# A change to a kernel

A Trainium2 kernel in raw Bass. Each change is traced through the code before it is run; then its result is given, and at the end why.

## The inputs

From the reference program:

~~~python
D_MODEL = 1024
BATCH = 1
SEQ = 256
DEPTH = 2
PLE_DIM = 256
N_EVEN = (DEPTH + 1) // 2
N_ODD = DEPTH // 2
DA_HEADS = 4
DA_HEAD_DIM = 64
DA_V_DIM = 2 * DA_HEAD_DIM
DA_QK_WIDTH = DA_HEADS * 2 * DA_HEAD_DIM
DA_WIDTH = DA_HEADS * DA_V_DIM
ROPE_THETA = 500000.0
ROT_DIM = DA_HEAD_DIM // 4
Q_BLOCK = 128
SC_WIDTH = 512
SC_WIDTH_CONV = 3
EVEN_IN_WIDTH = 3 * DA_QK_WIDTH // 2 * 2 // 2 * 0 + DA_QK_WIDTH * 2 + DA_WIDTH + 3 * SC_WIDTH
GM_WIDTH = D_MODEL
GM_GROUPS = 8
GM_GROUP_CH = GM_WIDTH // GM_GROUPS
GM_CHUNK = 128
D_FF = 2816
N_EXPERTS = 8
TOP_K = 2
MOE_BLOCK = 256
RMS_EPS = 1e-6
LN_EPS = 1e-5
HEAD_DIM = 64
D_MIX = D_MODEL
N_MIXERS = 4
N_GROUP_HEADS = D_MIX // (N_MIXERS * HEAD_DIM)
QB = 128
NEG = -1e30
TINY = 1e-30
BIG = 1e9
SWA_HEADS = N_GROUP_HEADS
SWA_KV_HEADS = 2
SWA_WINDOW = 128
MLA_HEADS = N_GROUP_HEADS
MLA_Q_RANK = 3 * D_MODEL // 16
MLA_KV_RANK = D_MODEL // 8
MLA_NOPE = 64
MLA_ROPE = 32
MLA_V = 64
ROPE_THETA_2 = 10000.0
NSA_CMP_LEN = 32
def setup_inputs(seed=0):
    out = dict(first_inputs(seed))
    for name, value in second_inputs(seed + 1).items():
        if name != "x":
            out[name + "_2"] = value
    return out
def setup_inputs(seed=0):
    import zlib
    import numpy as np
    out = dict(_drawn_inputs(seed))
    spreads = {}
    factors = {'ln_ple': 3.44,
     'c_ln_b': 4.944,
     'norm_mix_g_2': 8.0,
     'norm_mlp_g_2': 4.542,
     'b_ada_2': 2.674,
     'swa_sinks_2': 28.112,
     'mla_q_norm_g_2': 8.0,
     'mla_kv_norm_g_2': 8.0,
     'nsa_cmp_pos_k_2': 8.0,
     'nsa_cmp_pos_v_2': 31.15,
     'nsa_cmp_k_w1_2': 4.334,
     'nsa_cmp_k_w2_2': 4.198,
     'final_norm_g_2': 8.293}
    for name, (base, spread) in spreads.items():
        noise = np.random.default_rng([zlib.crc32(name.encode()), seed]).standard_normal(out[name].shape)
        drawn = base * np.exp(spread * noise) if base else spread * noise
        out[name] = jnp.asarray(drawn.astype(out[name].dtype))
    for name, factor in factors.items():
        out[name] = (out[name] * factor).astype(out[name].dtype)
    return out
~~~

## The kernel

This version passes the check below. Parts that the changes do not touch are left out, as marked.

~~~python
import math
from contextlib import ExitStack
import numpy as np
import concourse.bass as bass
from concourse import mybir
F32 = mybir.dt.float32
F32R = mybir.dt.float32r
I32 = mybir.dt.int32
U32 = mybir.dt.uint32
ALU = mybir.AluOpType
ACT = mybir.ActivationFunctionType
AX = mybir.AxisListType
P = 128
D = 1024
S = 256
KT = D // P
QB = S // P
BANK = 512
SLOT = 2048
HALF = SLOT // 2
RING = 6
PAIRS = 3
MOE_PAIRS = 4
F1 = 2816
NE = 8
J1 = F1 // 256
# ... lines 27 to 42 left out
IN_BANK = (0, 1, 2, 3, 2, 3, 2)
# ... lines 44 to 51 left out
W_PLE0 = W_FFN0 + 3 * J1
W_CIN = W_PLE0 + 5
W_COUT = W_CIN + 8
W_MOE = W_COUT + 4
W_PLE1 = W_MOE + 3 * J1 * NE
# ... lines 57 to 60 left out
ADA_SLOTS = 24
COLUMNS = 4 * KT
def stream_order():
# ... lines 64 to 66 left out
    for n in range(SLOTS):
        if n in hosts:
            host, first, put = hosts[n], n, 0
# ... lines 70 to 86 left out
        out.insert(0, ORDER[q][1])
    return out
# ... lines 89 to 94 stand in the diff
        held[b] = m
    return buffer, before
BUFFER, BEFORE = buffers_of_halves()
def reach(done):
# ... lines 99 to 105 left out
def down_slot(s):
    return W_MOE + (3 * s + 4 if s < STEPS - 1 else 3 * s + 2)
# ... lines 108 to 129 left out
RAW = (2, 3, 5)
# ... lines 131 to 150 left out
def build(nc, a, out):
    stream, consts, pos, c_in_row, lam_in, ln_rows, w_s, sinks, bada_rows, fin_row, x_in = (
        a[n] for n in ("stream", "consts", "pos", "c", "lam", "ln_rows", "w_s", "sinks", "bada_rows", "fin_row", "x"))
    with ExitStack() as ctx:
        def sb(name, shape, dt=F32):
            return ctx.enter_context(nc.sbuf_tensor(name, shape, dt))
        def sem(name):
            return ctx.enter_context(nc.semaphore(name))
        ps = ctx.enter_context(nc.psum_tensor("ps", [P, 8, BANK], F32))
# ... lines 160 to 162 left out
        x_hi = sb("x_hi", [P, KT, S], F32R)
        x_lo = sb("x_lo", [P, KT, S], F32R)
        h_hi = sb("h_hi", [P, 2, BANK], F32R)
        h_lo = sb("h_lo", [P, 2, BANK], F32R)
        resid = sb("resid", [P, QB, D])
        xT = sb("xT", [P, KT, S])
        rows = sb("rows", [P, QB, D])
        ff = sb("ff", [P, 3, BANK])
        arena = sb("arena", [P, 8192])
        grow = sb("grow", [P, 2, D])
        con = sb("con", [P, NCOLS])
        ones = sb("ones", [P, P])
# ... lines 175 to 177 left out
        csilu = sb("csilu", [P, KT])
# ... lines 179 to 204 left out
        hidc = sb("hidc", [P, 2, 16])
# ... lines 206 to 211 stand in the diff
        ident = col("ident")
# ... lines 213 to 244 left out
        acc_gates = arena[:, 6144:8192]
        acc = acc_gates.rearrange("p (a n) -> p a n", a=2)
        top_at = (nc.sbuf_usable_end - 2 * 4 * KT * P) // 64 * 64
# ... lines 248 to 250 left out
        w_hi3 = nc.alloc_sbuf_tensor_at("w_hi3", [P, HALF], F32R, offset=score_at)
        w_lo3 = nc.alloc_sbuf_tensor_at("w_lo3", [P, HALF], F32R, offset=score_at + 4 * HALF)
        y_hi = nc.alloc_sbuf_tensor_at("y_hi", [P, D], F32R, offset=top_at)
        y_lo = nc.alloc_sbuf_tensor_at("y_lo", [P, D], F32R, offset=top_at + 4 * D)
# ... lines 255 to 261 stand in the diff
        def half_buffer(m):
            b = BUFFER[m]
            return (w_hi[:, b, :], w_lo[:, b, :]) if b < PAIRS else (w_hi3[:, :], w_lo3[:, :])
        def bank(b, n=1):
# ... lines 266 to 269 left out
        half_done = sem("half_done")
# ... lines 271 to 277 left out
        bada_in = sem("bada_in")
# ... lines 279 to 286 left out
        first_rows = sem("first_rows")
        half_rows = sem("half_rows")
# ... lines 289 to 315 left out
        ple_split = sem("ple_split")
        bias_clear = sem("bias_clear")
        folded = sem("folded")
# ... lines 319 to 321 left out
        gates_summed = sem("gates_summed")
        gates_kept = sem("gates_kept")
        resid_ready = sem("resid_ready")
# ... lines 325 to 330 stand in the diff
        gated = sem("gated")
# ... lines 332 to 348 left out
        tokens_merged = sem("tokens_merged")
# ... lines 350 to 358 left out
                self.selT_kept = sem(name + "selT_kept")
# ... lines 360 to 395 left out
        moe = Pass("moe_", 0, landed, hi_ready, lo_ready, half_done, W_MOE)
        second_pass = Pass("more_", 1, more_landed, more_hi, more_lo, more_done, 0)
        EH = 2 * 3 * J1
# ... lines 399 to 405 stand in the diff
        def fitting(eng):
# ... lines 407 to 414 left out
        def _(sp):
            sp.dma_start(resid[:, :, :], x_in.rearrange("(b p) n -> p b n", p=P)).then_inc(resid_in, 16)
            def refill(start, end):
                for q in range(start, end):
                    if q >= RING:
                        kind, n = ORDER[q - RING]
                        sp.wait_ge({"work": lo_ready, "ada": folded}[kind], 2 * (n + 1))
# ... lines 422 to 432 left out
            for t in range(QB):
                sp.wait_ge(out_ready, t + 1)
                sp.dma_start(out[t * P:(t + 1) * P, :], rows[:, t, :]).then_inc(out_done, 16)
            sp.wait_ge(out_done, 16 * QB)
        @block.tensor
        def _(pe):
            def half_slot(m, shape):
                pe.wait_ge(lo_ready, m + 1)
                return [w.rearrange("p (k n) -> p k n", k=shape) for w in half_buffer(m)]
# ... lines 442 to 446 left out
            def keep_warm(n, b):
# ... lines 448 to 454 stand in the diff
                    return pe.transpose(at, (resid if k == 6 or k in RAW else rows)[:, t, c], ident)
                def scaled(n):
                    if k in RAW:
                        pe.wait_ge(resid_ready, 4 * (k - 1) + n + (n == 3 or k != 5))
# ... lines 459 to 471 stand in the diff
                            turn(0, late)
                        if k not in RAW:
                            scaled(3)
                    last = turn(1, f)
                    if f % 2:
                        last.then_inc(rowsT_ready, 1)
                unsplit[0] = KT * NORM_AT[k]
            def x_tile(k):
                if unsplit[0] is not None:
                    pe.wait_ge(normed, unsplit[0] + k + 1)
                    if k == KT - 1:
                        unsplit[0] = None
            def feature_tile(m, b, i):
# ... lines 485 to 489 left out
                last.then_inc(half_done, 1)
# ... lines 491 to 496 left out
            row_end = [None]
            def row_tile(m, lhs, b0, start, stop):
                w = half_slot(m, 1)
                for t in range(QB):
                    row_part(w, t, lhs, b0, start, stop)
                    if t == 1:
                        row_end[0].then_inc(half_done, 1)
            def row_part(w, t, lhs, b0, start, stop):
                for h in range(2):
                    row_end[0] = product(ps[:, b0 + 2 * t + h, :], [v[:, t * P:(t + 1) * P] for v in lhs],
                                            [v[:, 0, h * BANK:(h + 1) * BANK] for v in w], start, stop)
# ... lines 508 to 517 left out
            def last_rows(m, lhs, b0, start, ready=None):
                w = []
                for n in range(len(lhs)):
                    if n == 1 and ready is not None:
                        pe.wait_ge(hid_ready, ready)
                    w.append(half_slot(m + n, 1))
                    row_part(w[n], 0, lhs[n], b0, start and n == 0, n == len(lhs) - 1)
                row_end[0].then_inc(first_rows, 1)
                second_rows(w, lhs, b0, start)
            def cat_of_heads(v, k):
                return v[:, k // 2, k % 2 * S:(k % 2 + 1) * S]
            def row_product(n0, b0, branch=False, at_four=None):
                whole = KT - 3 if branch else KT
                for k in range(whole):
                    if k == 4 and at_four is not None:
                        at_four()
                    x_tile(k)
                    lhs = (x_hi[:, k, :], x_lo[:, k, :])
                    if at_four is not None and k < 4:
                        lhs = (cat_of_heads(h_hi, k), cat_of_heads(h_lo, k))
                    row_tile(2 * n0 + k, lhs, b0, k == 0, k == KT - 1)
                if branch:
                    last_rows(2 * n0 + whole, [(x_hi[:, k, :], x_lo[:, k, :]) for k in range(whole, KT)], b0, False)
# ... lines 541 to 656 left out
            def swiglu(n0):
# ... lines 658 to 660 left out
                for j in range(J1 + 1):
                    if j < J1:
                        up(n, [2 * (j % 2), 2 * (j % 2) + 1], j, ready)
                        n += 2
# ... lines 665 to 673 stand in the diff
            rowsT(0)
# ... lines 675 to 707 left out
            pe.wait_ge(catT_kept, 2)
# ... lines 709 to 725 stand in the diff
                pe.wait_ge(vn_ready, t + 1)
# ... lines 727 to 818 left out
            def moe_turn(s):
# ... lines 820 to 823 left out
                last.then_inc(moe.hidT_ready, 1)
            def moe_down(s):
                e, j = s // J1, s % J1
                pe.wait_ge(moe.hidT_lo, s + 1)
                if j == 0 and e >= 1:
                    pe.wait_ge(moe.y_kept, 2 * e)
                for kk in range(2):
# ... lines 831 to 835 left out
                    last.then_inc(half_done, 1)
            def moe_scatter():
                pe.wait_ge(moe.selT_kept, 1)
                for h in range(2):
# ... lines 840 to 846 stand in the diff
            def moe_step(s):
                e, j = s // J1, s % J1
                n, c0 = up_slot(s), P * (e % 2)
                if j == 0:
                    pe.wait_ge(moe.gathered_lo, 2 * e + 2)
                if s >= 2:
                    pe.wait_ge(moe.hid_ready, s - 1)
# ... lines 854 to 857 left out
                if e == NE - 1 and j == 5:
                    pe.wait_ge(moe.sel_ready, 2)
                    for t in range(QB):
                        last = pe.transpose(ps[:, 3, t * P:(t + 1) * P], sel[:, t, :], ident)
                    last.then_inc(moe.selT_ready, 1)
# ... lines 863 to 873 left out
            def expert(w, turn_, x):
# ... lines 875 to 922 left out
                pe.wait_ge(w.selT_kept, e(1, 1))
# ... lines 924 to 929 left out
            keep_warm(4, 2)
            gather(moe, 1)
            for s in range(STEPS):
# ... lines 933 to 957 stand in the diff
                        if i == 0 and t >= 4:
                            pe.wait_ge(projT_kept, job0 + t - 1)
# ... lines 960 to 967 stand in the diff
                pe.matmul(ps[:, 6, 0:S], ones[:, :], scratch[:, 0:S], start=True, stop=True)
                for k, r in enumerate((P, 64)):
                    last = pe.matmul(ps[:, 6, S:2 * S], ones[0:r, :], scratch[0:r, (k + 1) * S:(k + 2) * S],
# ... lines 971 to 1125 left out
        def _(dve):
            steps = [0]
            def link(ins):
                steps[0] += 1
                ins.then_inc(dve_step, 1)
                dve.wait_ge(dve_step, steps[0])
            split_at, split_end = [0], [2 * W_PLE1]
            def fold(slot):
                l, q = slot // ADA_SLOTS, PLACE["ada", slot]
                dve.wait_ge(landed[q % RING], 16 * (q // RING + 1))
                for h in range(2):
                    i = 2 * (slot % ADA_SLOTS) + h
                    src = ring[:, q % RING, h * HALF:(h + 1) * HALF]
                    if i < COLUMNS:
                        if i == 0:
                            dve.wait_ge(c_ready, l + 1)
                        elif i >= 2:
                            dve.wait_ge(folded, 2 * ADA_SLOTS * l + i - 1)
                        ins = dve.tensor_tensor_reduce(out=dots[:, i % 2, :], in0=src, in1=c_row, scale=1.0, scalar=0.0,
                                                       op0=ALU.mult, op1=ALU.add, accum_out=ada_sums[:, i:i + 1])
                    else:
                        k, part = (i - COLUMNS) // 2, i % 2
                        if k == 0:
# ... lines 1149 to 1156 stand in the diff
                    if m % 2 == 0:
                        for slot in ada_before(m // 2):
                            fold(slot)
                    dve.wait_ge(hi_ready, m + 1)
                    a = m % 2 * HALF
                    hi, lo = half_buffer(m)
                    q = PLACE["work", m // 2]
                    dve.tensor_tensor(lo, ring[:, q % RING, a:a + HALF], hi.bitcast(F32), ALU.subtract)\
                        .then_inc(lo_ready, 1)
                    split_at[0] = m + 1
            def slots_done(n):
                split_to(reach(2 * n))
                dve.wait_ge(half_done, 2 * n)
            def split(hi, lo, src):
                link(dve.tensor_copy(hi, src))
                return dve.tensor_tensor(lo, src, hi.bitcast(F32), ALU.subtract)
            roots = [0]
            def root(src, n, scale, eps):
                dve.tensor_scalar(stat[:, 0:n], src, scale, eps, ALU.mult, ALU.add).then_inc(root_asked, 1)
# ... lines 1176 to 1205 left out
            def scale(k, t):
# ... lines 1207 to 1210 left out
                else:
                    r = stat[:, 2 * t + 1:2 * t + 2] if k == 6 else stat[:, t:t + 1]
                    src, dst = (rows, resid) if k == 6 else (resid, rows)
# ... lines 1214 to 1223 left out
            def norm(k, gain, shift=None, next_half=None, before=None, between=None, early=False):
                if next_half is not None:
                    split_to(next_half + 1)
                if not early and k not in RAW:
                    ask_root(k, 1)
                if before is not None:
                    before()
                if k not in RAW:
                    scale(k, 1)
                if between is not None:
                    between()
                def modulate(f):
                    dve.wait_ge(rowsT_ready, 4 * k + f // 2 + 1)
                    dve.tensor_scalar(xT[:, f, :], ps[:, 4 + f // 2, (f % 2) * S:(f % 2 + 1) * S], gain[:, f:f + 1],
                                      shift[:, f:f + 1], ALU.mult, ALU.add).then_inc(gained, 1)
                turns = {0: (0, 1), 2: (4,), 3: (5,)} if shift is not None else {}
                for f in range(KT):
                    for ahead_ in turns.get(f, ()):
                        modulate(ahead_)
                    dve.wait_ge(normed_hi, KT * NORM_AT[k] + (f + 1 if shift is not None else f // 2 * 2 + 2))
                    hi = x_hi[:, f, :].bitcast(F32)
                    if shift is not None:
                        if f in OWN_TILES:
                            dve.wait_ge(gained, GAINED_AT[k] + OWN_TILES.index(f) + 1)
                        else:
                            dve.wait_ge(modulated, 4 * (k - 6) + ACT_TILES.index(f) + 1)
                        ins = dve.tensor_tensor(x_lo[:, f, :], xT[:, f, :], hi, ALU.subtract)
                    else:
                        ins = dve.scalar_tensor_tensor(out=x_lo[:, f, :], in0=ps[:, 4 + f // 2, (f % 2) * S:(f % 2 + 1) * S],
                                                       scalar=gain[:, f:f + 1], in1=hi, op0=ALU.mult, op1=ALU.subtract)
# ... lines 1254 to 1261 stand in the diff
            def add_branch(k, end, gate=None, b0=4):
                split_to(2 * end)
                branches[0] += 1
                def add(t, c):
                    src = bank(b0 + 2 * t, 2)[:, c]
                    if gate is not None:
                        link(dve.tensor_tensor(rows[:, t, c], src, gate[:, c], ALU.mult))
                        src = rows[:, t, c]
                    return dve.tensor_tensor(resid[:, t, c], resid[:, t, c], src, ALU.add)
                dve.wait_ge(first_rows, branches[0])
                add(0, slice(0, D)).then_inc(resid_ready, 2)
                dve.wait_ge(half_rows, branches[0])
                add(1, slice(0, BANK)).then_inc(resid_ready, 1)
                if k not in RAW and k != 4:
                    ask_root(k, 0)
                dve.wait_ge(half_done, 2 * end)
                add(1, slice(BANK, D)).then_inc(resid_ready, 1)
# ... lines 1279 to 1283 left out
            def attention_parts(layer):
                groups = attention_groups(layer)
                base = GROUP_BASE[0 if layer is None else layer + 1]
                def soften(i):
# ... lines 1288 to 1290 left out
                    src = bank(score_bank(layer, i), 2).rearrange("p (u k) -> p u k", u=4)[:, :, 0:kw]
# ... lines 1292 to 1319 left out
                def finish(i):
# ... lines 1321 to 1327 left out
                    src = ps[:, mix_bank(layer, g), 0:4 * w].rearrange("p (u n) -> p u n", u=4)
# ... lines 1329 to 1374 left out
            def keep_heads(gain):
                for t in range(QB):
                    dve.wait_ge(catT_hi, t + 1)
                    hi, lo = (v[:, :, :].rearrange("p a (b s) -> p (a b) s", b=2)[:, :, t * P:(t + 1) * P]
# ... lines 1379 to 1388 left out
            def keep_cat(count, before, gain=None):
                for n in range(count):
# ... lines 1391 to 1393 left out
                    src = ps[:, 4 + 2 * t + h, :].rearrange("p (f s) -> p f s", f=4)
                    hi = x_hi[at].bitcast(F32)
# ... lines 1396 to 1401 left out
            def first_heads(before):
                for t in range(QB):
                    dve.wait_ge(catT_hi, before + t + 1)
                    hi, lo = (v.rearrange("p (a b) s -> p a b s", b=2)[:, 0:4:3, :, t * P:(t + 1) * P]
# ... lines 1406 to 1408 left out
            def two_heads(f0, b, before):
                dve.wait_ge(catT_hi, before + 1)
                hi, lo = (v[:, f0:f0 + 2, :].rearrange("p f (t s) -> p t f s", t=2) for v in (x_hi, x_lo))
# ... lines 1412 to 1539 left out
            split(x_hi[:, 4:8, :], x_lo[:, 4:8, :], zh).then_inc(conv_ready, 1)
            dve.wait_ge(csilu_ready, 1)
            add_branch(1, W_OUT0 + 4)
            norm(1, gain(1), next_half=2 * (W_OUT0 + 4))
# ... lines 1544 to 1567 stand in the diff
                            dve.wait_ge(resid_ready, 4 * (k - 1) + 2 * t + 2)
                            last(t)
                        if (t, half) == (1, 0) and k not in RAW:
                            ask_root(k, 0)
                if k not in RAW:
                    scale(k, 0)
# ... lines 1574 to 1738 left out
            def expert(w, turn, x, at):
# ... lines 1740 to 1748 left out
                def lo(j):
# ... lines 1750 to 1753 left out
                for j in range(J1):
# ... lines 1755 to 1758 left out
                    dve.wait_ge(w.act_ready, e(J1, j + 1))
# ... lines 1760 to 1773 left out
            select(moe, 0)
            weigh()
            take(moe, [1, 2])
# ... lines 1777 to 1782 stand in the diff
            def gain_finals(t):
                dve.wait_ge(fin_in, 16)
# ... lines 1785 to 1797 stand in the diff
                        moe_merge(h, t).then_inc(resid_ready, 1)
                embedding()
# ... lines 1800 to 1802 left out
            with dve.Else():
                split_y(NE - 1)
                for h in range(2):
                    for t in range(QB):
# ... lines 1807 to 1813 stand in the diff
            for l in range(2):
                n0 = W_BLK + l * B_ALL
                if l == 0:
                    norm(6, modg[:, 0, :], ada[:, 0:8], next_half=2 * n0)
# ... lines 1818 to 1937 left out
        def _(act):
            steps = [0]
            def link(ins):
                steps[0] += 1
                ins.then_inc(act_step, 1)
                act.wait_ge(act_step, steps[0])
            split_at, split_end = [0], [2 * W_PLE1]
            def split_to(m_end):
                for m in range(split_at[0], min(m_end, split_end[0])):
                    q, a = PLACE["work", m // 2], m % 2 * HALF
                    act.wait_ge(landed[q % RING], 16 * (q // RING + 1))
                    if BEFORE[m] >= 0:
                        act.wait_ge(half_done, BEFORE[m] + 1)
                    act.activation(half_buffer(m)[0], ring[:, q % RING, a:a + HALF], ACT.Copy).then_inc(hi_ready, 1)
                    split_at[0] = m + 1
            def slots_done(n):
                split_to(reach(2 * n))
                act.wait_ge(half_done, 2 * n)
# ... lines 1956 to 1984 left out
            def norm_hi(k, splits=None, between=None):
                if k not in RAW:
                    square_rows(k, splits)
                elif splits is not None:
                    split_to(splits + PAIRS)
                if between is not None:
                    between()
                if k not in RAW and splits is not None:
                    split_to(splits + 2)
                def tile_(f):
                    act.wait_ge(rowsT_ready, 4 * k + f // 2 + 1)
                    return ps[:, 4 + f // 2, (f % 2) * S:(f % 2 + 1) * S]
                def modulate(f):
                    i = (k - 6) % 2
                    act.activation(xT[:, f, :], tile_(f), ACT.Identity, scale=modg[:, i, f:f + 1],
                                   bias=ada[:, 16 * i + f:16 * i + f + 1]).then_inc(modulated, 1)
                if k >= 6:
                    act.wait_ge(modg_ready, k - 5)
                turns = {0: 2, 2: 3, 4: 6, 6: 7}
                for f in range(KT):
                    if k < 6:
                        ins = act.activation(x_hi[:, f, :], tile_(f), ACT.Copy, scale=col("gain", 8 * k + f, 1))
                    else:
                        if f in turns:
                            modulate(turns[f])
                        if f in OWN_TILES:
                            act.wait_ge(gained, GAINED_AT[k] + OWN_TILES.index(f) + 1)
                        else:
                            act.wait_ge(modulated, 4 * (k - 6) + ACT_TILES.index(f) + 1)
                        ins = act.activation(x_hi[:, f, :], xT[:, f, :], ACT.Copy)
                    ins.then_inc(normed_hi, 1)
                if k in RAW:
                    square_rows(k)
# ... lines 2018 to 2030 left out
            def keep_input(n0, s):
                slots_done(n0 + IN_AT[s] + 1)
                src = ps[:, IN_BANK[s], :].rearrange("p (a s) -> p a s", a=2)
# ... lines 2034 to 2107 left out
            act.activation(v1.rearrange("p b n -> p (b n)"), bank(0, 2), ACT.Copy).then_inc(vrows_kept, 1)
# ... lines 2109 to 2122 left out
            keep_gate_tile(4)
            split_to(reach(2 * (W_BCH + 5)))
# ... lines 2125 to 2131 stand in the diff
                act.dma_start(c_row, c_in_row.partition_broadcast(P)).then_inc(c_in, 16)
            def activate_c(l):
                act.wait_ge(c_in, 16 * (l + 1))
                act.activation(c_row, c_row, ACT.Silu).then_inc(c_ready, 1)
            ask_c()
            for j in range(J1):
# ... lines 2138 to 2148 stand in the diff
                    act.wait_ge(gates_summed, 4 * l + n + 1)
                    if (l, n) == (1, 2):
# ... lines 2151 to 2158 stand in the diff
            act.dma_start(ln_g, ln_rows[0].partition_broadcast(P)).then_inc(ln_in, 16)
            act.dma_start(ln_b, ln_rows[1].partition_broadcast(P)).then_inc(ln_in, 16)
# ... lines 2161 to 2168 left out
            def keep_gated(t):
                for half in range(2):
                    act.wait_ge(catT_ready, 2 + 2 * t + half + 1)
                    act.activation(x_hi[:, 4 * half:4 * half + 4, t * P:(t + 1) * P],
                                   ps[:, 2 * t + half, :].rearrange("p (f s) -> p f s", f=4), ACT.Copy).then_inc(catT_hi, 1)
            u0 = 2 * (W_CIN + 4)
            split_to(reach(u0 - 1))
            act.wait_ge(half_done, u0)
# ... lines 2177 to 2215 left out
            def moe_hi(s):
                act.wait_ge(moe.hidT_ready, s + 1)
# ... lines 2218 to 2224 stand in the diff
                for h in range(2):
                    act.activation(to[:, h * BANK:(h + 1) * BANK], ps[:, 4 + h, :], ACT.Copy).then_inc(moe.y_kept, 1)
            def moe_step(s):
# ... lines 2228 to 2234 left out
                slots_done(n + 2)
# ... lines 2236 to 2242 stand in the diff
                take(w, [1, 2])
# ... lines 2244 to 2247 left out
            def expert(w, turn, x, at):
                def e(per, plus):
                    return turn * (2 * per) + (x * per + plus)
                def ahead(halves):
                    for m in range(at[0], min(x * EH + halves + PAIRS, BODY)):
# ... lines 2253 to 2255 left out
                        if m >= PAIRS:
                            act.wait_ge(w.done, turn * BODY + (2 * w.first + m + 1 - PAIRS))
# ... lines 2258 to 2260 left out
                def done(halves):
# ... lines 2262 to 2264 left out
                def hi(j):
                    act.wait_ge(w.hidT_ready, e(J1, j + 1))
                    c = 256 * (j % 2)
                    act.activation(h_hi[:, j % 2, 0:256], ps[:, 2, c:c + 256], ACT.Copy).then_inc(w.hidT_hi, 1)
                for j in range(J1):
# ... lines 2270 to 2274 left out
                    if j == 2:
                        act.wait_ge(w.selT_ready, e(1, 1))
                        act.activation(selT.rearrange("p b s -> p (b s)"), ps[:, 3, 0:256], ACT.Copy)\
                            .then_inc(w.selT_kept, 1)
# ... lines 2279 to 2285 left out
            take(moe, [1, 2])
# ... lines 2287 to 2297 stand in the diff
            counts = (steps, split_at, split_end)
# ... lines 2299 to 2305 stand in the diff
            for v, n in zip(counts, at_branch):
                v[:] = n
            with act.Else():
                keep_y(NE - 1)
                more_experts(second_pass)
                embedding()
            assert at_joint == [list(v) for v in counts], (at_joint, counts)
# ... lines 2313 to 2321 stand in the diff
                keep_input(n0, 2)
                slots_done(n0 + B_V + 2)
                act.activation(v2.rearrange("p b n -> p (b n)"), bank(4, 2), ACT.Copy).then_inc(vrows_kept, 1)
# ... lines 2325 to 2331 left out
                def keep_queries():
                    act.wait_ge(half_done, h0 + 2 * B_SMALL + 1)
                    act.activation(qm.rearrange("p h s -> p (h s)"), bank(2, 2), ACT.Copy).then_inc(mlaheads_kept, 1)
# ... lines 2335 to 2338 left out
                def keep_values():
                    act.wait_ge(half_done, h0 + 2 * B_SMALL + 2)
# ... lines 2341 to 2405 left out
        def _(pool):
# ... lines 2407 to 2416 left out
                root(w, w)
# ... lines 2418 to 2427 stand in the diff
            pool.affine_select(out=ws, in_=ws, pattern=[[0, 8], [1, P]], compare_op=ALU.is_ge, fill=0.0,
# ... lines 2429 to 2439 left out
            for e in range(1, NE):
                if e >= 2:
                    pool.wait_ge(moe.gather_ready, 2 * e)
                pool.dma_start(x_slots, x_store[e * P:(e + 1) * P, :]).then_inc(x_slots_in, 16)
                if e >= 2:
                    pool.wait_ge(moe.y_kept, 2 * (e - 1))
# ... lines 2446 to 2467 left out
def row_slots(w):
    return [row_tiles(w[j:j + 256], 2) for j in range(0, w.shape[0], 256)]
# ... lines 2470 to 2481 left out
        both = np.concatenate([w[:, 256 * j:256 * (j + 1)] for w in (w1, w3)], 1)
        out.append([row_tiles(both[0:512], 4), row_tiles(both[512:1024], 4)])
    return out
def lay_out(i):
    f = np.float32
    slots = []
# ... lines 2488 to 2490 left out
    slots += [row_tiles(wv[0:512], 4), row_tiles(wv[512:1024], 4)]
    gate_slots = tile_slots(w[:, 1536:3072])
    slots += [gate_slots[t // 2] for t in BCH_TILE]
# ... lines 2494 to 2500 stand in the diff
    m1, m3, m2 = (np.asarray(i[n])[0] for n in ("moe_w1", "moe_w3", "moe_w2"))
    ups, downs = [], []
    for e in range(NE):
        ups += expert_ups(m1[e], m3[e])
        downs += row_slots(m2[e])
# ... lines 2506 to 2512 stand in the diff
        halves = [w[:, D * n + P * f:D * n + P * (f + 1)].T for n in (0, 1, 3, 4) for f in range(KT)]
        halves += [w[P * k:P * (k + 1), D * n:D * (n + 1)] for k in range(KT) for n in (2, 5)]
# ... lines 2515 to 2564 left out
    half = 8
# ... lines 2566 to 2574 left out
    for n, (kind, first) in enumerate((("swa", 0), ("nsas", 1), ("moba", 2))):
# ... lines 2576 to 2622 left out
    con["ple"] = np.concatenate([row_tiles(np.ascontiguousarray(p[l, 0].T), 2) for l in range(2)], 1)
# ... lines 2624 to 2649 left out
~~~

## The check

Each version is built for the chip and then run in the instruction-level simulator with its race detector on. The run must end, and the outputs must be finite and agree with the reference within bounds. A version can fail by a data race, a semaphore race, a deadlock, NaN or inf, wrong values, a read of memory that it has not written, or a refusal by the build. The simulator fills memory that was never written with NaN and refuses most reads of bytes that still belong to an earlier tile.

## Change 1, to the kernel above

~~~diff
--- before.py
+++ after.py
@@ -89,6 +89,7 @@
 def buffers_of_halves():
     moe = range(2 * W_MOE, 2 * W_PLE1)
     buffer = [(m - moe.start) % MOE_PAIRS if m in moe else m % PAIRS for m in range(2 * SLOTS)]
+    buffer[2 * W_PLE0] = PAIRS
     held, before = {}, []
     for m, b in enumerate(buffer):
         before.append(held.get(b, -1))
@@ -206,6 +207,7 @@
         kcmp = sb("kcmp", [P, 16])
         vcmp = sb("vcmp", [P, 64])
         score_c = sb("score_c", [P, QB, 4, 16])
+        unread = sb("unread", [P, 1])
         def col(name, a=0, n=None):
             lo, hi = COLS[name]
             return con[:, lo + a:(lo + a + n if n is not None else hi)]
@@ -255,7 +257,11 @@
         y_slots = nc.alloc_sbuf_tensor_at("y_slots", [P, D], F32, offset=top_at)
         x_store = nc.dram_tensor("x_store", (NE * P, D), F32, kind="Internal").ap()
         y_store = nc.dram_tensor("y_store", ((NE - 1) * P, D), F32, kind="Internal").ap()
-        pickT = h_hi[:, 0, 256:512]
+        pickT = x_hi[:, 0:2, 0:P]
+        p_pairs = [[nc.alloc_sbuf_tensor_at(n, [P, 2, S], F32R, offset=top_at + 4 * 2 * S * i)[:, :, :]
+                    for i, n in enumerate(("p_hi", "p_lo"))],
+                   [v[:, :, S:2 * S] for v in (h_hi, h_lo)]]
+        grow_acc = grow[:, :, :].rearrange("p a n -> p (a n)")
         probT = nc.alloc_sbuf_tensor_at("probT", [P, 2, 8, P], F32, offset=top_at)
         scratch = xT[:, :, :].rearrange("p k s -> p (k s)")
         blk = scratch[:, 1024:1536].rearrange("p (v l n) -> p v l n", v=2, n=16)
@@ -325,6 +331,7 @@
         act_ready = sem("act_ready")
         hid_ready = sem("hid_ready")
         ple_gated = sem("ple_gated")
+        ple_hi = sem("ple_hi")
         gelu_done = sem("gelu_done")
         vn_ready = sem("vn_ready")
         u_first = sem("u_first")
@@ -399,7 +406,7 @@
         BODY = 2 * EH
         assert BODY // 2 % RING == 0 and BODY % PAIRS == 0
         def merge_bank(t):
-            return (6, 0)[t]
+            return (6, 4)[t]
         def overflowing(eng):
             eng.wait_ge(routed, 1)
             return eng.value_load(most_i[0:1, 0:1], min_val=0, max_val=S) > P
@@ -448,7 +455,7 @@
                 for _ in range(n):
                     pe.matmul(ps[:, b, :], x_hi[:, 6, 0:P], x_lo[:, 4:6, :].rearrange("p a s -> p (a s)"),
                               start=True, stop=True)
-            def rowsT(k):
+            def rowsT(k, between=None):
                 def turn(t, f):
                     at = ps[:, 4 + f // 2, (f % 2) * S + t * P:(f % 2) * S + (t + 1) * P]
                     c = slice(f * P, (f + 1) * P)
@@ -459,13 +466,15 @@
                     else:
                         pe.wait_ge(rows_scaled, SCALED_AT[k] + n)
                 if k in (1, 6, 7, 9):
-                    keep_warm(14, 6 if k in (7, 9) else 2)
+                    keep_warm(6 if k == 6 else 14, 2 if k == 1 else 6)
                 scaled(1)
                 for f in range(4):
                     turn(0, f)
                 scaled(2)
                 for f in range(KT):
                     if f == 4:
+                        if between is not None:
+                            between()
                         if k in RAW:
                             scaled(3)
                         for late in range(4, KT):
@@ -665,9 +674,9 @@
                     if j >= 1:
                         down(n, j - 1, ready, J1)
                         n += 1
-            def ada_gates(banks):
-                for n in range(4):
-                    pe.matmul(ps[:, banks[n], :], ones[:, :], acc[:, n // 2, n % 2 * BANK:(n % 2 + 1) * BANK],
+            def ada_gates(sums, first, last):
+                for n in range(first, last):
+                    pe.matmul(ps[:, n, :], ones[:, :], sums[:, n // 2, n % 2 * BANK:(n % 2 + 1) * BANK],
                               start=True, stop=True).then_inc(gates_summed, 1)
             pe.wait_ge(consts_in, 16)
             pe.wait_ge(consts_made, 1)
@@ -709,17 +718,31 @@
             row_product(W_OUT0, 4, branch=True, at_four=lambda: pe.wait_ge(conv_ready, 1))
             rowsT(1)
             swiglu(W_FFN0)
-            def ple(layer, n0):
-                row_product(n0, 0)
+            def p_part(layer, k, t):
+                m = 2 * (W_PLE0, W_PLE1)[layer] + k
                 pe.wait_ge(ple_split, layer + 1)
-                last_rows(2 * (n0 + 4), [[v[:, 0, k * S:(k + 1) * S] for v in (h_hi, h_lo)] for k in range(2)], 4, True)
-            pe.wait_ge(folded, 2 * ADA_SLOTS)
-            ada_gates((0, 1, 2, 3))
+                row_part(half_slot(m, 1), t, [v[:, k, :] for v in p_pairs[layer]], 0, k == 0, k == 1)
+                if t == 1:
+                    row_end[0].then_inc(half_done, 1)
+            def ple_gate(n0):
+                m = 2 * n0 + 2
+                w = [half_slot(m + k, 1) for k in range(2)]
+                for t in range(QB):
+                    x_tile(3 + 4 * t)
+                    for k in range(2):
+                        row_part(w[k], t, (x_hi[:, k, :], x_lo[:, k, :]), 4, k == 0, False)
+                        if t == 1:
+                            row_end[0].then_inc(half_done, 1)
+                for k in range(2, KT - 3):
+                    row_tile(m + k, (x_hi[:, k, :], x_lo[:, k, :]), 4, False, False)
+                last_rows(m + KT - 3, [(x_hi[:, k, :], x_lo[:, k, :]) for k in range(KT - 3, KT)], 4, False)
+            for t in range(QB):
+                p_part(0, 0, t)
             rowsT(2)
-            pe.wait_ge(gates_kept, 4)
-            ple(0, W_PLE0)
+            for t in range(QB):
+                p_part(0, 1, t)
+            ple_gate(W_PLE0)
             rowsT(3)
-            pe.wait_ge(ple_gated, 4)
             row_product(W_CIN, 0)
             def spatial(t):
                 pe.wait_ge(ws_masked, 1)
@@ -840,7 +863,7 @@
                     pe.wait_ge(y_split, h + 1)
                     c = slice(h * BANK, (h + 1) * BANK)
                     for t in range(QB):
-                        pick = pickT[:, t * P:(t + 1) * P]
+                        pick = pickT[:, t, :]
                         pe.matmul(ps[:, merge_bank(t) + h, :], pick, y_hi[:, c], start=True, stop=False)
                         pe.matmul(ps[:, merge_bank(t) + h, :], pick, y_lo[:, c], start=False, stop=True)\
                             .then_inc(moe.scattered, 1)
@@ -933,25 +956,35 @@
                 moe_step(s)
             moe_turn(STEPS - 1)
             moe_down(STEPS - 1)
+            def embedding():
+                rowsT(5, lambda: p_part(1, 0, 1))
+                for t in range(QB):
+                    p_part(1, 1, t)
+                ple_gate(W_PLE1)
             with pe.If(fitting(pe)):
+                p_part(1, 0, 0)
                 moe_scatter()
-                rowsT(5)
-                ple(1, W_PLE1)
+                embedding()
             with pe.Else():
                 moe_scatter()
                 more_experts(second_pass)
-                rowsT(5)
-                ple(1, W_PLE1)
+                p_part(1, 0, 0)
+                embedding()
             for l in range(2):
                 n0 = W_BLK + l * B_ALL
                 if l == 0:
-                    pe.wait_ge(ple_gated, 8)
+                    pe.wait_ge(folded, 2 * ADA_SLOTS)
+                    pe.wait_ge(resid_ready, 4 * 5 + 2)
+                    ada_gates(grow, 0, 2)
+                    for n in (2, 3):
+                        pe.wait_ge(resid_ready, 4 * 5 + n + 1)
+                        ada_gates(grow, n, n + 1)
                     rowsT(6)
                 else:
                     pe.wait_ge(folded, 4 * ADA_SLOTS)
-                    ada_gates((0, 1, 2, 3))
+                    ada_gates(acc, 0, 4)
                     rowsT(8)
-                    pe.wait_ge(gates_kept, 6)
+                pe.wait_ge(gates_kept, 4 * l + 2)
                 job0 = 10 + IN_SLOTS * l
                 def in_tile(t, halves=(0, 1)):
                     for i in halves:
@@ -960,8 +993,7 @@
                         feature_tile(2 * (n0 + IN_AT[t]) + i, IN_BANK[t], i)
                 in_tile(0)
                 in_tile(1)
-                if l == 1:
-                    pe.wait_ge(gates_kept, 8)
+                pe.wait_ge(gates_kept, 4 * l + 4)
                 in_tile(2)
                 value_rows(n0 + B_V)
                 pe.wait_ge(squares_ready, l + 1)
@@ -1149,8 +1181,9 @@
                             dve.wait_ge(bada_in, 16 * (l + 1))
                         else:
                             dve.wait_ge(folded, 2 * ADA_SLOTS * l + i - 1)
-                        ins = dve.scalar_tensor_tensor(out=acc[:, part, :], in0=src, scalar=csilu[:, k:k + 1],
-                                                       in1=acc[:, part, :], op0=ALU.mult, op1=ALU.add)
+                        sums = (grow, acc)[l]
+                        ins = dve.scalar_tensor_tensor(out=sums[:, part, :], in0=src, scalar=csilu[:, k:k + 1],
+                                                       in1=sums[:, part, :], op0=ALU.mult, op1=ALU.add)
                     ins.then_inc(folded, 1)
             def split_to(m_end):
                 for m in range(split_at[0], min(m_end, split_end[0])):
@@ -1254,8 +1287,10 @@
                     ins.then_inc(normed, 1)
                     if next_half is not None and k not in RAW and f == 3:
                         split_to(next_half + 2)
-                    if k in RAW and f < 2:
-                        split_to(2 * {2: W_PLE0, 3: W_CIN, 5: W_PLE1}[k] + 2 + f)
+                    if k == 3 and f < 2:
+                        split_to(2 * W_CIN + 2 + f)
+                    if k == 5 and f == 3:
+                        split_to(2 * W_PLE1 + 4)
             def gain(k):
                 return col("gain", 8 * k, 8)
             branches = [0]
@@ -1544,24 +1579,24 @@
             for j in range(J1):
                 hidden(j, lambda j: j + 1, W_FFN0 + swiglu_up(j) + 1, True)
             def split_ple(layer):
-                split(h_hi[:, 0, :], h_lo[:, 0, :], col("ple", 2 * S * layer, 2 * S)).then_inc(ple_split, 1)
+                hi, lo = p_pairs[layer]
+                dve.wait_ge(ple_hi, layer + 1)
+                dve.tensor_tensor(lo, col("ple", 2 * S * layer, 2 * S).rearrange("p (k s) -> p k s", k=2),
+                                  hi.bitcast(F32), ALU.subtract).then_inc(ple_split, 1)
+            split_ple(0)
+            split_to(2 * W_PLE0 + 1)
             add_branch(2, W_FFN0 + 3 * J1)
-            norm(2, gain(2), next_half=2 * W_PLE0)
-            split_ple(0)
+            norm(2, gain(2), next_half=2 * W_PLE0 + 3)
             late_roots(2)
             def ple(layer, k, last=None):
                 n = (W_PLE0, W_PLE1)[layer] + 5
                 split_to(2 * n)
                 branches[0] += 1
                 for t in range(QB):
-                    if t == 0:
-                        dve.wait_ge(first_rows, branches[0])
                     for half in range(2):
                         c = slice(half * BANK, (half + 1) * BANK)
-                        if t == 1:
-                            dve.wait_ge(*((half_rows, branches[0]), (half_done, 2 * n))[half])
                         dve.wait_ge(ple_gated, 4 * layer + 2 * t + half + 1)
-                        link(dve.tensor_tensor(rows[:, t, c], rows[:, t, c], ps[:, 4 + 2 * t + half, :], ALU.mult))
+                        link(dve.tensor_tensor(rows[:, t, c], rows[:, t, c], ps[:, 2 * t + half, :], ALU.mult))
                         ins = dve.tensor_tensor(resid[:, t, c], resid[:, t, c], rows[:, t, c], ALU.add)
                         ins.then_inc(resid_ready, 1)
                         if last is not None and half == 1:
@@ -1777,6 +1812,7 @@
             for s in range(STEPS):
                 moe_step(s)
             split_to(reach(2 * down_slot(STEPS - 1)))
+            split_ple(1)
             moe_lo(STEPS - 1)
             split_to(2 * W_PLE1)
             split_end[0] = 2 * SLOTS
@@ -1785,13 +1821,12 @@
                 dve.tensor_tensor(rows[:, t, :], resid[:, t, :], ln_g, ALU.mult).then_inc(finals_gained, 1)
             def embedding():
                 norm(5, gain(5))
-                split_ple(1)
                 late_roots(5)
                 ple(1, 6, gain_finals)
             counts = (steps, split_at, roots, norms, asked, branches, hids)
             at_branch = [list(v) for v in counts]
             with dve.If(fitting(dve)):
-                split_to(2 * W_PLE1 + 1)
+                split_to(2 * W_PLE1 + 2)
                 split_y(NE - 1)
                 for h in range(2):
                     for t in range(QB):
@@ -1807,7 +1842,7 @@
                         moe_merge(h, t).then_inc(moe.merged, 1)
                 dve.wait_ge(moe.merged, 4)
                 more_experts(second_pass)
-                split_to(2 * W_PLE1 + 1)
+                split_to(2 * W_PLE1 + 2)
                 dve.memset(most[:, 1:2], 0.0).then_inc(resid_ready, 4)
                 embedding()
             assert at_joint == [list(v) for v in counts], (at_joint, counts)
@@ -2125,7 +2160,7 @@
             keep_heads(sub8[:, 0:1])
             keep_gate_tile(5)
             act.wait_ge(bias_clear, 1)
-            act.dma_start(acc_gates[0:1, :], bada_rows[0:1, :]).then_inc(bada_in, 16)
+            act.dma_start(grow_acc[0:1, :], bada_rows[0:1, :]).then_inc(bada_in, 16)
             split_to(2 * (W_OUT0 + 4))
             norm_hi(1, 2 * (W_OUT0 + 4))
             def ask_c():
@@ -2138,11 +2173,19 @@
                 activations(j, W_FFN0 + swiglu_up(j) + 1, ACT.Silu, True)
                 if j == 0:
                     activate_c(0)
+            def split_p(layer):
+                act.activation(p_pairs[layer][0], col("ple", 2 * S * layer, 2 * S).rearrange("p (k s) -> p k s", k=2),
+                               ACT.Copy).then_inc(ple_hi, 1)
             def ple(layer):
-                slots_done((W_PLE0, W_PLE1)[layer] + 4)
+                end = (W_PLE0, W_PLE1)[layer] + 5
+                act.activation(unread[:, :], csilu[:, 0:1], ACT.Sigmoid)
+                split_to(2 * end)
                 roots_of((2, 5)[layer])
+                act.wait_ge(first_rows, (3, 5)[layer])
                 for b in range(4):
-                    act.activation(rows[:, b // 2, (b % 2) * BANK:(b % 2 + 1) * BANK], ps[:, b, :], ACT.Sigmoid,
+                    if b >= 2:
+                        act.wait_ge(*((half_rows, (3, 5)[layer]), (half_done, 2 * end))[b - 2])
+                    act.activation(rows[:, b // 2, (b % 2) * BANK:(b % 2 + 1) * BANK], ps[:, 4 + b, :], ACT.Sigmoid,
                                    scale=stat[:, b // 2:b // 2 + 1]).then_inc(ple_gated, 1)
             def keep_gates(l, *rows_of):
                 for n in [2 * r + h for r in rows_of for h in range(2)]:
@@ -2151,8 +2194,8 @@
                         act.wait_ge(resid_ready, 4 * 8)
                     act.activation(grow[:, n // 2, n % 2 * BANK:(n % 2 + 1) * BANK], ps[:, n, :], ACT.Copy)\
                         .then_inc(gates_kept, 1)
-            split_to(2 * W_PLE0 + 1)
-            norm_hi(2, 2 * W_PLE0, lambda: keep_gates(0, 0, 1))
+            split_p(0)
+            norm_hi(2, 2 * W_PLE0 + 1)
             ple(0)
             split_to(2 * W_CIN + 1)
             norm_hi(3, 2 * W_CIN)
@@ -2218,7 +2261,11 @@
                 c = 256 * (s % 2)
                 act.activation(h_hi[:, s % 2, 0:256], ps[:, 2, c:c + 256], ACT.Copy).then_inc(moe.hidT_hi, 1)
             def keep_y(e):
-                slots_done(down_slot(e * J1 + J1 - 1) + 1)
+                done = down_slot(e * J1 + J1 - 1) + 1
+                if e == NE - 1:
+                    act.wait_ge(half_done, 2 * done)
+                else:
+                    slots_done(done)
                 if e >= 1:
                     act.wait_ge(y_stored, 16 * min(e, NE - 1))
                 to = y_hi if e == NE - 1 else y_slots
@@ -2236,7 +2283,8 @@
                 act.activation(act_rows[:, s % 2, :], ps[:, s % 2, 0:256], ACT.Silu).then_inc(moe.act_ready, 1)
                 if e == NE - 1 and j == 5:
                     act.wait_ge(moe.selT_ready, 1)
-                    act.activation(pickT, ps[:, 3, 0:256], ACT.Copy).then_inc(moe.selT_kept, 1)
+                    act.activation(pickT, ps[:, 3, 0:256].rearrange("p (t c) -> p t c", t=2), ACT.Copy)\
+                        .then_inc(moe.selT_kept, 1)
                 if j == 8 and e + 1 < NE:
                     take(moe, [2 * e + 3, 2 * e + 4], P * ((e + 1) % 2))
             def more_experts(w):
@@ -2287,11 +2335,12 @@
             for s in range(STEPS):
                 moe_step(s)
             split_to(reach(2 * down_slot(STEPS - 1)))
+            split_p(1)
             moe_hi(STEPS - 1)
             split_to(2 * W_PLE1)
             def embedding():
                 split_end[0] = 2 * SLOTS
-                split_to(2 * W_PLE1 + PAIRS)
+                split_to(2 * W_PLE1 + 4)
                 act.dma_start(ln_g, fin_row[0].partition_broadcast(P)).then_inc(fin_in, 16)
                 norm_hi(5)
                 ple(1)
@@ -2299,7 +2348,7 @@
             at_branch = [list(v) for v in counts]
             with act.If(fitting(act)):
                 split_end[0] = 2 * SLOTS
-                split_to(2 * W_PLE1 + 1)
+                split_to(2 * W_PLE1 + 2)
                 keep_y(NE - 1)
                 embedding()
             at_joint = [list(v) for v in counts]
@@ -2313,9 +2362,8 @@
             for l in range(2):
                 n0 = W_BLK + l * B_ALL
                 split_to(2 * n0)
-                norm_hi(6 + 2 * l, 2 * n0, (lambda: keep_gates(1, 0)) if l == 1 else None)
-                if l == 1:
-                    keep_gates(1, 1)
+                norm_hi(6 + 2 * l, 2 * n0, lambda: keep_gates(l, 0))
+                keep_gates(l, 1)
                 h0 = 2 * n0
                 keep_input(n0, 0)
                 keep_input(n0, 1)
@@ -2418,10 +2466,9 @@
             norm_roots()
             root(0, 8)
             pool.wait_ge(roped, 1)
-            pool.memset(acc_gates, 0.0).then_inc(bias_clear, 1)
+            pool.memset(grow_acc, 0.0).then_inc(bias_clear, 1)
             for k in (1, 2):
                 norm_roots()
-            pool.wait_ge(gates_summed, 4)
             pool.memset(x_slots, 0.0).then_inc(zeros_made, 1)
             norm_roots()
             pool.wait_ge(ln_in, 16 * 3)
@@ -2494,7 +2541,7 @@
     slots += row_slots(np.asarray(i["a_w_out"])[0])
     slots += swiglu_slots(*(np.asarray(i[n])[0] for n in ("ffn_w1", "ffn_w3", "ffn_w2")), tile_slots)
     pg, pp = np.asarray(i["ple_gate"]), np.asarray(i["ple_proj"])
-    slots += row_slots(pg[0]) + row_slots(pp[0])
+    slots += row_slots(pp[0]) + row_slots(pg[0])
     w = np.asarray(i["c_w_in"])[0]
     slots += row_slots(w[:, 1024:2048]) + row_slots(w[:, 0:1024])
     slots += row_slots(np.asarray(i["c_w_out"])[0])
@@ -2506,7 +2553,7 @@
     for s in range(STEPS + 1):
         slots += ups[s] if s < STEPS else []
         slots += [downs[s - 1]] if s >= 1 else []
-    slots += row_slots(pg[1]) + row_slots(pp[1])
+    slots += row_slots(pp[1]) + row_slots(pg[1])
     ada = []
     for l in range(2):
         w = np.asarray(i["w_ada_2"])[l]
~~~

### Trace

1. Hunks, in order.
- `buffer[2 * W_PLE0] = PAIRS`: one half moves to `w_hi3`/`w_lo3`.
- `unread` added, 4 bytes per partition.
- `pickT` moves to `x_hi[:, 0:2, 0:P]`; `p_pairs` and `grow_acc` are new names.
- semaphore `ple_hi` added.
- `merge_bank` changes from (6, 0) to (6, 4).
- `rowsT` takes `between`; warm-up counts and banks change.
- `ada_gates` takes the sums and a range.
- `ple` becomes `p_part` (banks 0-3) plus `ple_gate` (banks 4-7).
- scatter indexes `pickT[:, t, :]`.
- PE tail: `embedding`, and the gate sums move to block 0.
- DVE: `sums`, the splits in `norm`, `split_ple`, `ple`, and the MoE tail.
- ACT: bias DMA target, `split_p`, `ple`, `keep_gates`, `keep_y`, pick copy, MoE tail.
- Pool: memset target changes and the `gates_summed` wait goes.
- Host: projection slots come before gate slots, twice.

2. Slot order. The host now puts one projection slot first and then four gate slots. `p_part` uses m = 2·W_PLE0 + 0 and + 1. `ple_gate` starts at `2 * n0 + 2`, takes k = 0, 1, then 2..4, then three in `last_rows`, which is 8 halves up to + 9. The five slots are covered once each, in order, and each half gives one `half_done`.

3. Does the extra buffer stall layer 0? Half 2W sits in buffer 3. Half 2W+3 has the residue of 2W and so follows 2W−3, which the FFN has finished. `norm(2, ..., next_half=2 * W_PLE0 + 3)` splits to 2W+4, and ACT's `split_to(splits + PAIRS)` with splits = 2W+1 also reaches 2W+4. `ple_gate` takes halves 2 and 3 together, and both are ready. No cycle. What else occupies `score_at` then is in left-out lines.

4. `p_pairs[0]` lies at `top_at`: two tensors of 2·256·4 = 2048 bytes, inside the 8192 bytes reserved. ACT writes hi and increments `ple_hi`; DVE waits `ple_hi`, writes lo and increments `ple_split`; PE waits `ple_split`. The float32r operands come from ACT and DVE writes. That chain closes.

5. Layer 0 PSUM. `p_part(0, 0, t)` writes banks 0-3. The last FFN pair there was read before `hid_ready`, on which the last `down` waits. `ple_gate` writes banks 4-7 after `x_tile(3)`, then `x_tile(7)` before the second token block. Is bank 6 or 7 overwritten while the transposes are being read? For t = 0 it writes banks 4 and 5, after tile 3's lo, so features 0-3 are consumed. For t = 1 it writes 6 and 7 after tile 7. DVE's lo follows ACT's hi through `normed_hi`. Ordered.

6. `pickT` in `x_hi[:, 0:2, 0:P]`. Expert 7 reads columns from `P * (e % 2)` = 128. Expert 6 used 0..127 and its up products end before s = 7·J1. `take` at j == 8 runs only for e + 1 < NE. ACT writes at j == 5 after `selT_ready`, so the region is free. The matching `p_pairs[1]` uses h columns 256..511, disjoint from the 0:256 used by `moe_hi`.

7. MoE tail, fitting branch. PE runs `p_part(1, 0, 0)` (banks 0, 1), then `moe_scatter()`, then `rowsT(5, ...)`. The old bank 0 for token block 1 would clash with the projection, so `merge_bank(1)` is 4. The scatter writes, in order: h=0,t=0 bank 6; h=0,t=1 bank 4; h=1,t=0 bank 7; h=1,t=1 bank 5. Are banks 4 and 5 free of expert 7's output? `keep_y` reads them as `ps[:, 4 + h, :]`, and the scatter waits `y_split, h + 1`, which depends on that copy. The write side is ordered.

8. Who reads banks 4 and 5 next, and who overwrites them? DVE merges in the order `for h in range(2): for t in range(QB)`, each with `moe_merge(h, t).then_inc(resid_ready, 1)`. `resid_ready` stands at 16 from four earlier blocks of 4. So 17 means (0,0) merged, 18 (0,1), 19 (1,0), 20 (1,1). The body of `moe_merge` is left out, but the scattered sums sit at `merge_bank(t) + h`, so (0,1) needs bank 4 and (1,1) needs bank 5.

9. PE in `rowsT(5)`: `scaled(n)` waits `4 * (k - 1) + n + (n == 3 or k != 5)`. For k = 5 this is 17 at n = 1, 18 at n = 2 and 20 at n = 3. No warm-up runs for k = 5. After 17, `for f in range(4): turn(0, f)` transposes into `ps[:, 4 + f // 2, ...]`: f = 0, 1 in bank 4, f = 2, 3 in bank 5. At 17 only the bank 6 sum is merged. DVE's next instruction reads bank 4 for (0,1), and nothing makes PE wait for it.

10. Could another wait cover it? Between the last scatter matmul and `turn(0, 0)` the printed PE code holds only the wait for 17. `between` runs at f == 4, too late. Even after 18, `turn(1, 2)` and `turn(1, 3)` write bank 5 before 20 says (1,1) is merged. With the old mapping the token block 1 sums were in banks 0 and 1, and banks 6 and 7 were rewritten only after 20. This is a PE write against a DVE read in one bank and quadrant. The Trainium skill's PSUM page says the chip does not arbitrate this: it raises a collision error, and colliding reads return mostly wrong data. The sum for token block 1 can also be replaced by transposed data.

11. Which branch runs? 256 tokens at two experts each over 8 experts average 64 per expert, and `fitting` needs at most 128, so the fitting branch is likely. In the Else branch `resid_ready` gets its 4 only after all merges, so that path lacks this fault.

12. Rest. ACT's `split_to(2 * W_PLE1 + 4)` makes half 3 wait for half 0, finished by `p_part(1, 0, 1)` at f == 4. That point needs DVE merges, `ple_split` and lo of half 0, which DVE splits by `split_to(2 * W_PLE1 + 2)` first. No cycle. `ada_gates(grow, ...)` waits for `folded`, and `keep_gates` overwrites row r of `grow` after its sum arrives. Layer 1 accumulates in `acc`; its bias DMA is in left-out lines. `unread` reads `csilu`, written earlier.

13. Weighing. No earlier stop was found in the printed lines. The unordered overwrite of banks 4 and 5 by `rowsT(5)` follows directly from printed waits, and DVE's merge of (0,1) is due just as PE is released. The forecast is a data race; wrong values would be its consequence.

Verdict before the run: it fails with a data race (chance of passing: 6 in 100).

### Result

The version failed with a data race.

~~~text
PsumBankConflict: PSUM bank conflict (core 0): PE WRITE(ps) and the earlier DVE READ(ps) both use PSUM bank 4, partitions 0-31, and nothing orders them: the earlier instruction is DVE instruction #1239 and engine PE is only synchronized with DVE instructions through #1238.
Prior Instruction I-17343 : DVE TensorScalarPtr wait:S[tokens_merged]>=4 out=[dt.float32@resid_set+1024:[[2048, 128], [1, 512]]] in=[dt.float32@ps_set+2048:[[4096, 128], [1, 512]], dt.float32@gate_set+16:[[18, 128], [1, 1]], dt.float32@resid_set+1024:[[2048, 128], [1, 512]]] op0=AluOpType.mult reverse0=False op1=AluOpType.add reverse1=False apply_transpose=False is_tensor_scalar_addr=False is_scalar_tensor_tensor=True is_tensor_tensor_scan=False negate_second_output=False  update:S[resid_ready]++1
Current Instruction I-8656 :  PE Matmult wait:S[resid_ready]>=17 out=[dt.float32@ps_set+2048:[[4096, 128], [1, 128]]] in=[dt.float32@con_set+346:[[4576, 128], [1, 128]], dt.float32@resid_set:[[2048, 128], [1, 128]]] start_tensor_calc=True stop_tensor_calc=True is_transpose=True tile_size=(128, 128) tile_position=(0, 0) 
~~~

## Trying a fix

Steps 9 and 10 found this: the transpose behind `resid_ready` >= 17 writes bank 4, which DVE #1239 still reads, PE knowing only #1238. Bank 5 needs the final merge, 20, so one wait in the fitting branch covers both banks.

~~~diff
--- before.py
+++ after.py
@@ -965,4 +965,5 @@
                 p_part(1, 0, 0)
                 moe_scatter()
+                pe.wait_ge(resid_ready, 4 * 5)
                 embedding()
             with pe.Else():
~~~

Count 20 follows all four merges, so no transpose can touch banks 4 or 5 while DVE reads them. The merges need only the scatter and halves already split, and `p_part(1, 0, 1)` follows without needing `normed`, so no cycle appears. The remaining risk is a later fault in the second embedding or in the gate sums taken from `grow`, whose surrounding lines are partly left out. The printed waits there look complete. Chance of passing: 82 in 100.

The patched version passed the check.

The run confirms that no reported conflict is left in banks 4 and 5; the patched version was not run on a chip. The patch cures the fault. It gives up transposes before count 20, although bank 4 is free from 18, and `p_part(1, 0, 1)` now also waits, though it writes banks 2 and 3. The waits of `scaled` for `k == 5` are another place to mend. The try's statement that the merges need only the scatter and split halves rests on the left-out body of `moe_merge` and is too short: the message shows the reported merge waiting for `tokens_merged` >= 4 as well. What raises that count is not printed; the passing run shows that it closes no cycle.

## Why change 1 failed

The deciding rule is that a count proves only the reads ordered before its increment: 17 covers one merge, in bank 6. It comes from the code and the message. Before the change token block 1's sums lay in banks 0 and 1, and banks 6 and 7 were rewritten only after 20. A run on a chip could go wrong too, by the collision rule that step 10 cites, and the overwritten sums could be lost as well.

The trace in hindsight. The forecast was right. Steps 8 and 9 decided it, and they hold. Step 10's further overlap in bank 5 is real in the code but is not the reported pair; the patched version removes it with the same wait. Step 11 took the fitting branch from an average, a guess; the reported merge increments `resid_ready` itself, which settles that the fitting branch's instruction is meant. Step 8 inferred the left-out body of `moe_merge`; the message confirms it for (0, 1). Steps 3 and 12 left the use of `score_at` and layer 1's bias load open; the passing run raises no fault there.

To carry over. When a change moves partial sums into PSUM banks that a later stage reuses, list the bank each semaphore count proves drained, and compare it with the bank of every write released at that count.
